# A change to a kernel

A Trainium2 kernel in Tile for eight cores. Each change is traced through the code before it is run; then its result is given, and at the end why.

## The inputs

From the reference program:

~~~python
D_MODEL = 2048
BATCH = 1
SEQ = 256
DEPTH = 2
N_MIXERS = 2
N_META = 16
BLOCK = 128
WINDOW = 128
A_HEAD_DIM = 64
A_Q_HEADS = D_MODEL // A_HEAD_DIM
A_KV_HEADS = A_Q_HEADS // 8
A_GROUP = A_Q_HEADS // A_KV_HEADS
A_WIDTH = A_Q_HEADS * A_HEAD_DIM
A_KV_WIDTH = A_KV_HEADS * A_HEAD_DIM
A_IN = 2 * A_WIDTH + 2 * A_KV_WIDTH
B_HEAD_DIM = 128
B_HEADS = D_MODEL // B_HEAD_DIM
B_WIDTH = B_HEADS * B_HEAD_DIM
B_IN = 4 * B_WIDTH
B_PAD = BLOCK - N_META
N_BUCKETS = 32
MAX_DISTANCE = 128
N_A_LAYERS = (DEPTH + 1) // 2
N_B_LAYERS = DEPTH // 2
DEEPNORM_ALPHA = (2.0 * DEPTH) ** 0.25
DEEPNORM_BETA = (8.0 * DEPTH) ** -0.25
LN_EPS = 1e-5
NEG = -1e30
kernel_name = "hybrid_swa_sink_stickbreak_deepnorm"
_drawn_inputs = setup_float32
def setup_float32(seed: int = 0) -> dict:
    key = jax.random.key(0)
    ks = jax.random.split(key, 10)
    f32 = jnp.float32
    nrm = jax.random.normal
    x = nrm(ks[0], (BATCH, SEQ, D_MODEL), f32)
    meta_tokens = nrm(ks[1], (N_META, D_MODEL), f32)
    rel_bias = 0.5 * nrm(ks[2], (N_BUCKETS, A_Q_HEADS), f32)
    w_in_a = nrm(ks[3], (N_A_LAYERS, D_MODEL, A_IN), f32) * D_MODEL ** -0.5
    sinks_a = 0.5 * nrm(ks[4], (N_A_LAYERS, A_Q_HEADS), f32)
    w_out_a = nrm(ks[5], (N_A_LAYERS, A_WIDTH, D_MODEL), f32) * (A_WIDTH ** -0.5 * DEEPNORM_BETA)
    w_in_b = nrm(ks[6], (N_B_LAYERS, D_MODEL, B_IN), f32) * D_MODEL ** -0.5
    w_out_b = nrm(ks[7], (N_B_LAYERS, B_WIDTH, D_MODEL), f32) * (B_WIDTH ** -0.5 * DEEPNORM_BETA)
    ln_g = 1.0 + 0.02 * nrm(ks[8], (DEPTH, D_MODEL), f32)
    ln_b = 0.02 * nrm(ks[9], (DEPTH, D_MODEL), f32)
    return {"x": x, "meta_tokens": meta_tokens, "rel_bias": rel_bias,
            "w_in_a": w_in_a, "sinks_a": sinks_a, "w_out_a": w_out_a,
            "w_in_b": w_in_b, "w_out_b": w_out_b, "ln_g": ln_g, "ln_b": ln_b}
def setup_float32(seed=0):
    import zlib
    import numpy as np
    out = dict(_drawn_inputs(seed))
    spreads = {}
    factors = {'rel_bias': 3.276, 'sinks_a': 35.307}
    for name, (base, spread) in spreads.items():
        noise = np.random.default_rng([zlib.crc32(name.encode()), seed]).standard_normal(out[name].shape)
        drawn = base * np.exp(spread * noise) if base else spread * noise
        out[name] = __import__('jax').numpy.asarray(drawn.astype(out[name].dtype))
    for name, factor in factors.items():
        out[name] = (out[name] * factor).astype(out[name].dtype)
    return out
def setup_inputs():
    return {k: jnp.asarray(v).astype(jnp.bfloat16) for k, v in setup_float32(0).items()}
~~~

## The kernel

This version passes the check below.

~~~python
import math
from contextlib import ExitStack
import numpy as np
import ml_dtypes
from concourse import mybir
import concourse.bass as bass
BF = mybir.dt.bfloat16
F32 = mybir.dt.float32
ACT = mybir.ActivationFunctionType
ALU = mybir.AluOpType
AX = mybir.AxisListType
NEG = -1e30
L = 272
ALPHA = (2.0 * 2) ** 0.25
EPS = 1e-5
GROUPS = [list(range(8))]
bf16 = ml_dtypes.bfloat16
def input_shard_spec():
    C = ("core_a", "core_b", "hbm")
    return {
        "w_out_a": (None, None, C),
        "w_out_b": (None, None, C),
        "sinks_a": (None, C),
        "rel_bias": (None, C),
        "ln_g": (None, C),
        "ln_b": (None, C),
    }
def _bucket(d):
    if d < 16:
        return d
    v = np.float32(np.log(np.float32(d) / np.float32(16)))
    v = np.float32(v / np.float32(math.log(128 / 16)))
    return min(16 + int(np.float32(v * np.float32(16))), 31)
def _consts():
    c = np.zeros((128, 960), np.float32)
    i = np.arange(128)
    j = np.arange(16)
    c[i, i] = 1.0
    c[i, 128 + 127 - i] = 1.0
    c[j, 256 + 15 - j] = 1.0
    c[:, 288:416] = -(i[:, None] >= i[None, :]).astype(np.float32)
    c[:, 416:544] = -1.0
    tri = np.where(i[:, None] >= i[None, :], NEG, 0.0)
    m = np.zeros((128, 416), np.float32)
    m[:, 0:256] = np.where(i[:, None] >= 16 + np.arange(256)[None, :], NEG, 0.0)
    m[:, 256:384] = tri
    m[:, 400:416] = NEG
    m[0:16, 400:416] = tri[0:16, 0:16]
    c[:, 544:960] = m
    oh = np.zeros((33, 400), np.float32)
    for x in range(400):
        d = 127 - (x - 144)
        if 0 <= d < 128:
            oh[_bucket(d), x] = 1.0
        else:
            oh[32, x] = 1.0
    return c.astype(bf16), oh.astype(bf16)
def kernel(tc, ins, outs):
    nc = tc.nc
    cst, onehot = _consts()
    cst_d = nc.inline_tensor(cst, name="cst_tab")
    oh_d = nc.inline_tensor(onehot, name="onehot_tab")
    x, meta = ins["x"][0], ins["meta_tokens"]
    wa, wb = ins["w_in_a"][0], ins["w_in_b"][0]
    out = outs[0]
    SYNC = mybir.DependencyInfo(mybir.DependencyClass.Sync, mybir.DependencyReason.DATA)
    def after(later, earlier):
        tc.add_manual_dep(later.ins, earlier.ins.name, SYNC, reason="keep the DMA engines for the exchange")
    with ExitStack() as es:
        sb = es.enter_context(tc.sbuf_pool(name="sb", bufs=1))
        ps = es.enter_context(tc.psum_pool(name="ps", bufs=1))
        dr = es.enter_context(tc.tile_pool(name="dr", bufs=1, space=bass.MemoryType.DRAM))
        def T(shape, dt, name):
            return sb.tile(shape, dt, name=name)
        def bank(i, shape, dt, name):
            return ps.tile(shape, dt, name=name, tag=f"bank{i}")
        def mm(o_, l_, r_, start=False, stop=False):
            nc.tensor.matmul(o_, l_, r_, start=start, stop=stop)
        def mmx(o_, l_, r_, start=False, stop=False):
            nc.tensor.matmul(o_, l_, r_, start=start, stop=stop, skip_group_check=True)
        def warm(n, src, b, name, cols=256):
            j = bank(b, [128, cols], F32, name)
            for _ in range(n):
                mm(j[:], src[:, 0:128], src[:, 0:cols], start=True, stop=True)
        es.enter_context(tc.manual_schedule(engines={mybir.EngineType.SP, mybir.EngineType.Pool, mybir.EngineType.PE, mybir.EngineType.Activation, mybir.EngineType.DVE}))
        X = T([128, 2, 2048], BF, "X")
        xv = x.rearrange("(t p) d -> p t d", p=128)
        idt = T([128, 288], BF, "idt")
        XM = T([128, 256], BF, "XM")
        relx = T([33, 4], BF, "relx")
        oh = T([33, 400], BF, "oh")
        uv = T([4, 400], BF, "uv")
        scr = dr.tile([4, 400], BF, name="scr")
        sink4 = T([128, 4], BF, "sink4")
        rel31 = T([128, 4], BF, "rel31")
        b1 = T([128, 4, 256], BF, "b1")
        b2 = T([128, 4, 272], BF, "b2")
        KD = T([128, 2, L], BF, "KD")
        gl = T([128, 2, 2], BF, "gl")
        nc.gpsimd.dma_start(out=rel31[:], in_=ins["rel_bias"][31].partition_broadcast(128))
        nc.gpsimd.dma_start(out=sink4[:], in_=ins["sinks_a"][0].partition_broadcast(128))
        nc.gpsimd.memset(b2[:], 0.0)
        nc.vector.memset(relx[32:33, :], NEG)
        nc.scalar.dma_start(out=relx[0:32, :], in_=ins["rel_bias"][:, :])
        nc.scalar.dma_start(out=oh[:], in_=oh_d[:, :])
        nc.scalar.dma_start(out=idt[:], in_=cst_d[:, 0:288])
        nc.scalar.dma_start(out=XM[:], in_=meta.rearrange("t (c f) -> c t f", c=8))
        def load_x(c):
            nc.sync.dma_start(out=X[:, :, 512 * c:512 * c + 512], in_=xv[:, :, 512 * c:512 * c + 512])
        load_x(0)
        load_x(1)
        nc.scalar.preload_act_table_set("exp_and_others")
        pid = nc.sync.partition_id()
        pid_act = nc.scalar.partition_id()
        wz = T([128, 512], BF, "wz")
        nc.vector.memset(wz[:], 0.0)
        warm(7, wz, 7, "warm0", 512)
        OA = [T([128, 8, L], BF, f"OA{t}") for t in range(2)]
        RA = [T([128, 8, 274], BF, f"RA{f}") for f in range(2)]
        SA = T([8, 2, L], F32, "SA")
        OB0 = T([128, 8, 256], BF, "OB_0")
        OB1 = [T([128, 8, 128], BF, f"OB_1{tt}") for tt in range(2)]
        SA2 = [T([128, 8, 6], F32, f"SA2_{tt}") for tt in range(2)]
        FIN = [T([128, 8, 256], BF, f"FIN{tt}") for tt in range(2)]
        shared = [t_[:] for t_ in (*OA, *RA, SA, OB0, *OB1, *SA2, *FIN)]
        cc = es.enter_context(tc.collective(replica_groups=GROUPS, shared_outs=shared, sems=len(shared)))
        free = list(cc.sems)
        def gather(dst, src, pat="R p f -> S p R f"):
            sem = free.pop(0)
            n = cc.remote_dma_broadcast_einops(dst[:], src, remote_sem=sem, repeat=pat)
            trig = cc.last_trigger
            cc.wait_inc(sem, n, acquire=[dst[:]])
            return trig
        cs = T([128, 672], BF, "cs")
        ident = idt[:, 0:128]
        antiJ = idt[:, 128:256]
        J16 = idt[:, 256:288]
        negU = cs[:, 0:128]
        neg1 = cs[:, 128:256]
        maskB = cs[:, 256:672]
        WKV = T([128, 16, 128], BF, "WKV")
        WQ = T([128, 16, 256], BF, "WQ")
        WG = T([128, 16, 256], BF, "WG")
        wav = wa.rearrange("(k p) n -> p k n", p=128)
        def load_kv(a, b):
            ks = slice(a, b)
            nc.sync.dma_start(out=WKV[:, ks, 0:64], in_=wav[:, ks, bass.ds(kvoff + 2048, 64)])
            nc.sync.dma_start(out=WKV[:, ks, 64:128], in_=wav[:, ks, bass.ds(kvoff + 2304, 64)])
        def load_q(k0, k1):
            nc.sync.dma_start(out=WQ[:, k0:k1, :], in_=wav[:, k0:k1, bass.ds(pid * 256, 256)])
        kvoff = (pid // 2) * 64
        load_kv(0, 4)
        load_q(0, 4)
        load_kv(4, 8)
        load_q(4, 8)
        load_x(2)
        load_x(3)
        load_kv(8, 12)
        load_q(8, 12)
        load_kv(12, 16)
        WOA = T([128, 16, 256], BF, "WOA")
        WB = T([128, 4, 16, 256], BF, "WB")
        WOB = T([128, 16, 256], BF, "WOB")
        wbv = wb.rearrange("(k p) (g n) -> p k g n", p=128, g=4)
        g2 = T([128, 2, 256], BF, "g2")
        def load_wb(g, a, b):
            ks = slice(4 * a, 4 * b)
            return nc.sync.dma_start(out=WB[:, g, ks], in_=wbv[:, ks, g, bass.ds(pid * 256, 256)])
        sc = scr[:]
        def toep(off, np_, nj):
            return bass.AP(tensor=sc.tensor, offset=sc.offset + off, ap=[[1, np_], [400, 4], [1, nj]])
        sk = T([128, 9], F32, "sk")
        nsk = T([128, 9], F32, "nsk")
        onesb = T([128, 1], BF, "onesb")
        ones8 = T([8, 128], BF, "ones8")
        epst = T([128, 1], F32, "epst")
        glf = T([128, 2, 2], F32, "glf")
        mine2 = T([128, 2, 274], BF, "mine2")
        ag = T([128, 2, 2], F32, "ag")
        nc.gpsimd.memset(KD[64:128, 0, :], 0.0)
        nc.gpsimd.memset(KD[0:64, 1, :], 0.0)
        nc.gpsimd.memset(onesb[:], 1.0)
        nc.gpsimd.memset(ones8[:], 1.0)
        nc.gpsimd.memset(epst[:], EPS)
        nc.gpsimd.tensor_copy(sk[:, 0:4], sink4[:])
        nc.gpsimd.tensor_copy(sk[:, 5:9], sink4[:])
        for h in range(4):
            nc.gpsimd.tensor_copy(sk[32 * h:32 * h + 32, 4:5], sink4[32 * h:32 * h + 32, h:h + 1])
        nc.gpsimd.tensor_scalar(nsk[:], sk[:], -1.0, None, ALU.mult)
        HT = T([128, 16, L], BF, "HT")
        def flip(k2):
            pt = bank(3 + k2 % 2, [128, 2, 256], BF, "pt%d" % (k2 % 2))
            for kk in range(2):
                fs = slice(256 * k2 + 128 * kk, 256 * k2 + 128 * kk + 128)
                for tt in range(2):
                    nc.tensor.transpose(pt[:, kk, 128 * tt:128 * tt + 128], X[:, tt, fs], ident)
            if k2 % 2 == 0:
                nc.scalar.copy(HT[:, 2 * k2:2 * k2 + 2, 16:272], pt[:])
            else:
                nc.vector.tensor_copy(HT[:, 2 * k2:2 * k2 + 2, 16:272], pt[:])
        hv = HT[:].rearrange("p (c j) t -> p j c t", j=2)
        pu = bank(5, [4, 400], F32, "pu")
        mm(pu[:], relx[:], oh[:], start=True, stop=True)
        nc.vector.tensor_copy(uv[:], pu[:])
        nc.gpsimd.dma_start(out=scr[:], in_=uv[:])
        nc.gpsimd.dma_start(out=gl[:, 0, :], in_=ins["ln_g"][0].rearrange("(f p) -> p f", p=128))
        nc.gpsimd.dma_start(out=gl[:, 1, :], in_=ins["ln_b"][0].rearrange("(f p) -> p f", p=128))
        nc.sync.dma_start(out=b1[:], in_=toep(16, 128, 256))
        nc.sync.dma_start(out=b2[0:16], in_=toep(0, 16, 272))
        load_q(12, 14)
        load_q(14, 16)
        for c in range(2):
            ks = slice(8 * c, 8 * c + 8)
            nc.sync.dma_start(out=WG[:, ks, :], in_=wav[:, ks, bass.ds(pid * 256 + 2560, 256)])
        nc.sync.dma_start(out=WOA[:], in_=ins["w_out_a"][0].rearrange("(k p) n -> p k n", p=128))
        load_wb(1, 0, 2)
        load_wb(1, 2, 4)
        nc.sync.dma_start(out=cs[:], in_=cst_d[:, 288:960])
        load_wb(0, 0, 1)
        nc.gpsimd.tensor_copy(b1[:, :, 0:16], rel31[:].unsqueeze(2).to_broadcast([128, 4, 16]))
        nc.gpsimd.tensor_copy(b2[0:16, :, 0:16], rel31[0:16].unsqueeze(2).to_broadcast([16, 4, 16]))
        flip(0)
        flip(1)
        for j in range(2):
            ptm = bank(6 + j, [128, 8, 16], BF, f"ptm{j}")
            nc.tensor.transpose(ptm[:].rearrange("p c t -> p (c t)"), XM[:, 128 * j:128 * j + 128], ident)
            nc.vector.tensor_copy(hv[:, j, :, 0:16], ptm[:])
        flip(2)
        flip(3)
        S0 = bank(5, [128, 4, 128], F32, "S0")
        S1 = [bank(6, [128, 2, 256], F32, "S1a"), bank(7, [128, 2, 256], F32, "S1b")]
        akv = bank(0, [128, L], F32, "akv")
        aq = [bank(1, [128, L], F32, "aq0"), bank(2, [128, L], F32, "aq1")]
        def kv(k):
            mm(akv[:], WKV[:, k, :], HT[:, k, :], start=(k == 0), stop=(k == 15))
        def qq(k, j):
            mm(aq[j][:], WQ[:, k, 128 * j:128 * j + 128], HT[:, k, :], start=(k == 0), stop=(k == 15))
        def kvs(a, b):
            for k in range(a, b):
                kv(k)
        def qqs(a, b):
            for j in range(2):
                for k in range(a, b):
                    qq(k, j)
        kvs(0, 4)
        qqs(0, 4)
        kvs(4, 8)
        qqs(4, 6)
        flip(4)
        flip(5)
        qqs(6, 8)
        flip(6)
        flip(7)
        kvs(8, 12)
        qqs(8, 12)
        kvs(12, 16)
        qqs(12, 14)
        mmx(S0[:], antiJ, b1[:, :, 128:256], start=True)
        for p in range(2):
            mmx(S1[p][:], antiJ, b1[:, 2 * p:2 * p + 2, :], start=True)
        qqs(14, 16)
        VT = T([128, L], BF, "VT")
        QT = T([128, 2, L], BF, "QT")
        nc.vector.tensor_copy(KD[0:64, 0, :], akv[0:64, :])
        nc.vector.tensor_copy(KD[64:128, 1, :], akv[0:64, :])
        nc.scalar.mul(QT[:, 0, :], aq[0][:], 0.125)
        nc.vector.tensor_scalar(QT[:, 1, :], aq[1][:], 0.125, None, ALU.mult)
        nc.vector.tensor_copy(VT[:], akv[:])
        for h in range(4):
            mmx(S0[:, h, :], QT[:, h // 2, 0:128], KD[:, h % 2, 0:128], stop=(h == 3))
        S2 = bank(3, [128, L], F32, "S2")
        for h in range(4):
            mmx(S2[32 * h:32 * h + 32, :], J16, b2[:, h, :], start=True)
            mmx(S2[32 * h:32 * h + 16, :], QT[:, h // 2, 256:272], KD[:, h % 2, :], stop=True)
        for p in range(2):
            for hh in range(2):
                mmx(S1[p][:, hh, :], QT[:, p, 128:256], KD[:, hh, 0:256], stop=(hh == 1))
        V = T([128, 3, 64], BF, "V")
        pv = bank(4, [128, 3, 128], BF, "pv")
        nc.tensor.transpose(pv[:, 0, :], VT[:, 0:128], ident)
        nc.tensor.transpose(pv[:, 1, :], VT[:, 128:256], ident)
        nc.tensor.transpose(pv[0:16, 2, :], VT[:, 256:272], ident)
        mx = T([128, 9], F32, "mx")
        nm = T([128, 9], F32, "nm")
        den = T([128, 9], F32, "den")
        esk = T([128, 9], F32, "esk")
        P0 = T([128, 4, 128], BF, "P0")
        P1 = T([128, 4, 256], BF, "P1")
        P2 = T([128, L], BF, "P2")
        units = {"0a": (S0[:, 0:2, :], [P0[:, h, :] for h in (0, 1)], 0, 2),
                 "0b": (S0[:, 2:4, :], [P0[:, h, :] for h in (2, 3)], 2, 4),
                 "2": (S2[:].unsqueeze(1), [P2[:]], 4, 5),
                 "1a": (S1[0][:], [P1[:, h, :] for h in range(0, 2)], 5, 7),
                 "1b": (S1[1][:], [P1[:, h, :] for h in range(2, 4)], 7, 9)}
        def rowmax(u):
            S, P, a, b = units[u]
            nc.vector.tensor_reduce(mx[:, a:b], S, AX.X, ALU.max)
            nc.vector.scalar_tensor_tensor(nm[:, a:b], mx[:, a:b], -1.0, nsk[:, a:b], ALU.mult, ALU.min)
        def exps(u):
            S, P, a, b = units[u]
            for i, p_ in enumerate(P):
                nc.scalar.activation(p_, S[:, i, :], ACT.Exp, bias=nm[:, a + i:a + i + 1], accum_out=den[:, a + i:a + i + 1])
        def sinks(a, b):
            nc.gpsimd.tensor_tensor(esk[:, a:b], sk[:, a:b], nm[:, a:b], ALU.add)
            nc.scalar.activation(esk[:, a:b], esk[:, a:b], ACT.Exp)
        def recip(a, b):
            nc.vector.tensor_tensor(den[:, a:b], den[:, a:b], esk[:, a:b], ALU.add)
            nc.vector.reciprocal(den[:, a:b], den[:, a:b])
        def norm(u):
            S, P, a, b = units[u]
            for i, p_ in enumerate(P):
                nc.vector.tensor_scalar(p_, p_, den[:, a + i:a + i + 1], None, ALU.mult)
        aG = [bank(1, [128, L], F32, "ag0"), bank(2, [128, L], F32, "ag1")]
        EG = T([128, 2, L], F32, "EG")
        SG = T([128, 2, L], F32, "SG")
        def gate_a(t, k0, k1):
            for k in range(k0, k1):
                mm(aG[t][:], WG[:, k, 128 * t:128 * t + 128], HT[:, k, :], start=(k == 0), stop=(k == 15))
        def tanh_a(t):
            return nc.scalar.activation(EG[:, t, :], aG[t][:], ACT.Tanh, scale=0.5)
        def silu_a(t):
            nc.vector.scalar_tensor_tensor(SG[:, t, :], EG[:, t, :], 1.0, aG[t][:], ALU.add, ALU.mult)
        PT0 = T([128, 4, L], BF, "PT0")
        PT1 = T([128, 4, 144], BF, "PT1")
        PT2 = T([16, 4, 16], BF, "PT2")
        p0t = bank(0, [128, 4, 128], BF, "p0t")
        p2t = bank(4, [128, 3, 128], BF, "p2t")
        ptb = [bank(5, [128, 2, 256], BF, "ptb0"), bank(3, [128, 2, 256], BF, "ptb1")]
        O = [bank(6, [128, L], F32, "O0"), bank(7, [128, L], F32, "O1")]
        mine1 = [T([128, L], BF, f"mine1_{t}") for t in range(2)]
        v2 = lambda ap: ap.rearrange("p (h i) -> p h i", h=4)[:, :, 0:16]
        def flip_p1(p):
            for hh in range(2):
                h = 2 * p + hh
                nc.tensor.transpose(ptb[p][:, hh, 0:128], P1[:, h, 0:128], ident)
                nc.tensor.transpose(ptb[p][:, hh, 128:256], P1[:, h, 128:256], ident)
            cp = nc.scalar.copy if p else nc.vector.tensor_copy
            cp(PT0[:, 2 * p:2 * p + 2, 128:256], ptb[p][:, :, 0:128])
            cp(PT1[:, 2 * p:2 * p + 2, 0:128], ptb[p][:, :, 128:256])
        def pv_a(p):
            for hh in range(2):
                h = 2 * p + hh
                hp = slice(64 * hh, 64 * hh + 64)
                mmx(O[p][hp, :], V[:, 0, :], PT0[:, h, :], start=True)
                mmx(O[p][hp, 128:272], V[:, 1, :], PT1[:, h, :])
                mmx(O[p][hp, 256:272], V[0:16, 2, :], PT2[:, h, :], stop=True)
        def out_a(p):
            return nc.vector.scalar_tensor_tensor(mine1[p][:], O[p][:], 0.5, SG[:, p, :], ALU.mult, ALU.mult)
        rowmax("0a")
        rowmax("0b")
        exps("0a")
        exps("0b")
        gate_a(0, 0, 16)
        rowmax("2")
        sinks(0, 4)
        exps("2")
        rowmax("1a")
        exps("1a")
        rowmax("1b")
        sinks(4, 9)
        exps("1b")
        nc.gpsimd.tensor_copy(glf[:], gl[:])
        nc.gpsimd.tensor_copy(mine2[:, :, 272:273], gl[:, 0, :].unsqueeze(2))
        nc.gpsimd.tensor_copy(mine2[:, :, 273:274], gl[:, 1, :].unsqueeze(2))
        nc.gpsimd.tensor_scalar(ag[:], glf[:], ALPHA, None, ALU.mult)
        recip(0, 4)
        norm("0a")
        norm("0b")
        gate_a(1, 0, 2)
        for h in range(4):
            nc.tensor.transpose(p0t[:, h, :], P0[:, h, :], ident)
        nc.scalar.copy(V[:, 0:2, :], pv[:, 0:2, 64:128])
        nc.scalar.copy(V[0:16, 2, :], pv[0:16, 2, 64:128])
        nc.scalar.copy(PT0[:, :, 0:128], p0t[:])
        recip(4, 7)
        norm("2")
        norm("1a")
        gate_a(1, 2, 6)
        nc.tensor.transpose(p2t[:, 0, :], P2[:, 0:128], ident)
        nc.tensor.transpose(p2t[:, 1, :], P2[:, 128:256], ident)
        nc.tensor.transpose(p2t[0:16, 2, :], P2[:, 256:272], ident)
        recip(7, 9)
        norm("1b")
        nc.scalar.copy(PT0[:, :, 256:272], v2(p2t[:, 0, :]))
        nc.scalar.copy(PT1[:, :, 128:144], v2(p2t[:, 1, :]))
        nc.scalar.copy(PT2[:], v2(p2t[0:16, 2, :]))
        flip_p1(0)
        tanh_a(0)
        gate_a(1, 6, 11)
        silu_a(0)
        flip_p1(1)
        pv_a(0)
        m1 = [out_a(0)]
        gate_a(1, 11, 16)
        last_tanh = tanh_a(1)
        silu_a(1)
        pv_a(1)
        m1.append(out_a(1))
        warm(9, P1[:].rearrange("p h k -> p (h k)"), 5, "warm1")
        for t in range(2):
            trig = gather(OA[t], mine1[t][:])
        after(load_wb(0, 1, 3), m1[1])
        load_wb(0, 3, 4)
        load_wb(3, 0, 1)
        tab = nc.scalar.preload_act_table_set("natural_log_exp_and_others")
        after(tab, last_tanh)
        after(tab, m1[1])
        HS = T([128, 2, L], F32, "HS")
        HG = T([128, 2, L], F32, "HG")
        hs = HT[:, bass.ds(pid_act * 2, 2), :]
        nc.scalar.mul(HS[:], hs, ALPHA)
        for f in range(2):
            nc.scalar.mul(HG[:, f, :], HS[:, f, :], glf[:, 0, f:f + 1])
        Y = [bank(3, [128, L], F32, "Y0"), bank(4, [128, L], F32, "Y1")]
        for t in range(2):
            for f in range(2):
                for R in range(8):
                    mm(Y[f][:], WOA[:, 2 * R + t, 128 * f:128 * f + 128], OA[t][:, R, :],
                       start=(t == 0 and R == 0), stop=(t == 1 and R == 7))
        Rr = T([128, 2, L], F32, "Rr")
        Rb = T([128, 2, L], BF, "Rb")
        Rq = T([128, 2, L], BF, "Rq")
        st = [bank(6, [1, L], F32, "st0"), bank(7, [1, L], F32, "st1")]
        mstat = T([1, 2, L], F32, "mstat")
        m2 = []
        for f in range(2):
            m2.append(nc.vector.scalar_tensor_tensor(mine2[:, f, 0:L], Y[f][:], glf[:, 0, f:f + 1], HG[:, f, :], ALU.mult, ALU.add))
            nc.vector.tensor_tensor(Rr[:, f, :], Y[f][:], HS[:, f, :], ALU.add)
            nc.scalar.activation(Rq[:, f, :], Rr[:, f, :], ACT.Square)
            nc.vector.tensor_copy(Rb[:, f, :], Rr[:, f, :])
        warm(3, mine2[:, 1, :], 5, "warm2a")
        for f in range(2):
            mm(st[0][:], onesb[:], Rb[:, f, :], start=(f == 0), stop=(f == 1))
            mm(st[1][:], onesb[:], Rq[:, f, :], start=(f == 0), stop=(f == 1))
        nc.vector.tensor_copy(mstat[:, 0, :], st[0][:])
        ms = nc.scalar.copy(mstat[:, 1, :], st[1][:])
        for f in range(2):
            gather(RA[f], mine2[:, f, :])
        trig = gather(SA, mstat[:], "R p a f -> S (R p) a f")
        after(load_wb(3, 1, 4), ms)
        load_wb(2, 0, 2)
        load_wb(2, 2, 4)
        nc.sync.dma_start(out=WOB[:], in_=ins["w_out_b"][0].rearrange("(k p) n -> p k n", p=128))
        nc.sync.dma_start(out=g2[:, 0, :], in_=ins["ln_g"][1].partition_broadcast(128))
        nc.sync.dma_start(out=g2[:, 1, :], in_=ins["ln_b"][1].partition_broadcast(128))
        pb = [bank(0, [128, L], F32, "pb0"), bank(1, [128, L], F32, "pb1")]
        mu = T([128, L], F32, "mu")
        msq = T([128, L], F32, "msq")
        var = T([128, L], F32, "var")
        rstd = T([128, L], F32, "rstd")
        BQ = T([128, 2, 256], BF, "BQ")
        BK = T([128, 2, L], BF, "BK")
        BVT = T([128, 2, L], BF, "BVT")
        BG = T([128, 2, 256], F32, "BG")
        BV = T([128, 2, 3, 128], BF, "BV")
        gbs = T([128, 8, 2], F32, "gbs")
        H1 = T([128, 2, L], BF, "H1")
        hu = T([128, 2, L], F32, "hu")
        QS = 128.0 ** -0.5
        zt = {}
        def zb(ti, g, t, bk, a=0, b=16):
            lo = 16 if g in (0, 3) else 0
            N = L - lo
            if a == 0:
                zt[ti] = (bank(bk, [128, N + 2], F32, f"z{ti}"), g, t, lo, N)
            z = zt[ti][0]
            for i in range(a, b):
                f, R = i // 8, i % 8
                mm(z[:], WB[:, g, 2 * R + f, 128 * t:128 * t + 128], RA[f][:, R, lo:274], start=(i == 0), stop=(i == 15))
        def stats():
            for s in range(2):
                mm(pb[s][:], ones8[:], SH[:, s, :], start=True)
                mm(pb[s][:], ones8[:], SL[:, s, :], stop=True)
            nc.vector.tensor_scalar(mu[:], pb[0][:], 1.0 / 2048, None, ALU.mult)
            nc.scalar.activation(msq[:], pb[0][:], ACT.Square, scale=1.0 / 2048)
            nc.vector.scalar_tensor_tensor(var[:], pb[1][:], 1.0 / 2048, msq[:], ALU.mult, ALU.subtract)
            nc.vector.tensor_scalar(var[:], var[:], 0.0, EPS, ALU.max, ALU.add)
            nc.scalar.activation(var[:], var[:], ACT.Ln)
            nc.scalar.activation(rstd[:], var[:], ACT.Exp, scale=-0.5)
        tt1 = {}
        def evac1(ti):
            z, g, t, lo, N = zt[ti]
            sc_ = QS if g == 0 else 1.0
            t1 = tt1[ti] = T([128, L], F32, f"t1_{ti % 3}")
            nc.vector.scalar_tensor_tensor(t1[:, 0:N], mu[:, lo:], z[:, N:N + 1], z[:, 0:N], ALU.mult, ALU.subtract)
            nc.vector.tensor_scalar(gbs[:, ti, :], z[:, N:N + 2], sc_, None, ALU.mult)
        def evac2(ti):
            z, g, t, lo, N = zt[ti]
            sc_ = QS if g == 0 else 1.0
            t1 = tt1[ti]
            nc.vector.tensor_tensor(t1[:, 0:N], t1[:, 0:N], rstd[:, lo:], ALU.mult)
            dst = {0: BQ, 1: BK, 2: BVT, 3: BG}[g][:, t, :]
            nc.scalar.activation(dst, t1[:, 0:N], ACT.Identity, bias=gbs[:, ti, 1:2], scale=-sc_)
        def evac(ti):
            evac1(ti)
            evac2(ti)
        SBK, OBK = {}, {}
        sps, ws = {}, {}
        def vflip(h, bk):
            pvb = bank(bk, [128, 3, 128], BF, f"pvb{h}")
            nc.tensor.transpose(pvb[:, 0, :], BVT[:, h, 0:128], ident)
            nc.tensor.transpose(pvb[:, 1, :], BVT[:, h, 128:256], ident)
            nc.tensor.transpose(pvb[0:16, 2, :], BVT[:, h, 256:272], ident)
            nc.vector.tensor_copy(BV[:, h, 0:2], pvb[:, 0:2])
            nc.vector.tensor_copy(BV[0:16, h, 2], pvb[0:16, 2])
        eB = [T([128, 416], F32, f"eB{h}") for h in range(2)]
        def mask(h, bk):
            S = SBK[h] = bank(bk, [128, 416], F32, f"SB{h}")
            mmx(S[:], ident, maskB, start=True)
        def scores(h):
            S = SBK[h]
            mmx(S[:, 0:256], BK[:, h, 0:128], BQ[:, h, :])
            mmx(S[:, 256:400], BK[:, h, 128:256], BQ[:, h, 112:256])
            mmx(S[0:16, 400:416], BK[:, h, 256:272], BQ[:, h, 240:256], stop=True)
        def softplus1(h):
            nc.vector.tensor_scalar(eB[h][:], SBK[h][:], 30.0, None, ALU.min)
            nc.scalar.activation(eB[h][:], eB[h][:], ACT.Exp)
            nc.scalar.activation(eB[h][:], eB[h][:], ACT.Ln, bias=1.0)
        def softplus2(h):
            sp = sps[h] = T([128, 416], BF, f"spB{h}")
            nc.vector.tensor_tensor(sp[:], SBK[h][:], eB[h][:], ALU.max)
        def weights(h):
            S, sp = SBK[h], sps[h]
            w = ws[h] = T([128, 416], BF, f"wB{h}")
            mmx(S[:, 0:256], negU, sp[:, 0:256])
            mmx(S[:, 256:400], negU, sp[:, 256:400])
            mmx(S[:, 112:256], neg1, sp[:, 256:400])
            mmx(S[:, 240:256], neg1[0:16, :], sp[0:16, 400:416])
            mmx(S[:, 384:400], neg1[0:16, :], sp[0:16, 400:416])
            mmx(S[0:16, 400:416], negU[0:16, 0:16], sp[0:16, 400:416], stop=True)
        def wexp(h):
            nc.scalar.activation(ws[h][:], SBK[h][:], ACT.Exp)
        def outs_b(h, bk):
            w = ws[h]
            o = OBK[h] = bank(bk, [128, 256], F32, f"OB{h}")
            mmx(o[:], BV[:, h, 0, :], w[:, 0:256], start=True)
            mmx(o[:, 112:256], BV[:, h, 1, :], w[:, 256:400])
            mmx(o[:, 240:256], BV[0:16, h, 2, :], w[0:16, 400:416], stop=True)
        mine3 = [T([128, 256], BF, f"mine3_{h}") for h in range(2)]
        eg = [T([128, 256], F32, f"eg{h}") for h in range(2)]
        def gate1(h):
            nc.vector.tensor_scalar(eg[h][:], BG[:, h, :], -1.0, 80.0, ALU.mult, ALU.min)
            nc.scalar.activation(eg[h][:], eg[h][:], ACT.Exp)
        def gate2(h):
            nc.scalar.activation(eg[h][:], eg[h][:], ACT.Ln, bias=1.0)
            nc.scalar.activation(eg[h][:], eg[h][:], ACT.Exp, scale=-1.0)
        def gate3(h):
            nc.vector.tensor_tensor(BG[:, h, :], BG[:, h, :], eg[h][:], ALU.mult)
        def ship(h):
            return nc.vector.tensor_tensor(mine3[h][:], OBK[h][:], BG[:, h, :], ALU.mult)
        SH = T([8, 2, L], BF, "SH")
        SL = T([8, 2, L], BF, "SL")
        nc.vector.tensor_copy(SH[:], SA[:])
        nc.vector.tensor_tensor(SL[:], SA[:], SH[:], ALU.subtract)
        zb(0, 1, 0, 2)
        stats()
        evac1(0)
        zb(1, 0, 0, 3)
        evac1(1)
        evac2(0)
        evac2(1)
        mask(0, 5)
        zb(2, 1, 1, 4)
        scores(0)
        softplus1(0)
        evac(2)
        zb(3, 0, 1, 6)
        softplus2(0)
        evac(3)
        for f in range(2):
            nc.gpsimd.tensor_tensor(hu[:, f, :], Rr[:, f, :], mu[:], ALU.subtract)
            nc.gpsimd.tensor_tensor(hu[:, f, :], hu[:, f, :], rstd[:], ALU.mult)
            nc.gpsimd.tensor_scalar(H1[:, f, :], hu[:, f, :], ag[:, 0, f:f + 1], ag[:, 1, f:f + 1], ALU.mult, ALU.add)
        mask(1, 0)
        zb(4, 3, 0, 7, 0, 4)
        weights(0)
        wexp(0)
        zb(4, 3, 0, 7, 4, 12)
        scores(1)
        softplus1(1)
        zb(4, 3, 0, 7, 12, 16)
        evac(4)
        softplus2(1)
        zb(5, 2, 0, 2, 0, 8)
        weights(1)
        wexp(1)
        gate1(0)
        zb(5, 2, 0, 2, 8, 16)
        gate2(0)
        evac(5)
        gate3(0)
        zb(6, 3, 1, 3, 0, 12)
        vflip(0, 1)
        zb(6, 3, 1, 3, 12, 16)
        outs_b(0, 4)
        ship(0)
        gather(OB0, mine3[0][:])
        evac(6)
        z7 = [bank(7, [128, 130], F32, "z7a"), bank(2, [128, 144], F32, "z7b")]
        def zb7(p, a, b):
            cols = slice(144, 274) if p == 0 else slice(0, 144)
            for i in range(a, b):
                f, R = i // 8, i % 8
                mm(z7[p][:], WB[:, 2, 2 * R + f, 128:256], RA[f][:, R, cols], start=(i == 0), stop=(i == 15))
        t7 = [T([128, 144], F32, f"t7_{p}") for p in range(2)]
        def evac7(p):
            N, lo = ((128, 144), (144, 0))[p]
            nc.vector.scalar_tensor_tensor(t7[p][:, 0:N], mu[:, lo:lo + N], gbs[:, 7, 0:1], z7[p][:, 0:N], ALU.mult, ALU.subtract)
            nc.vector.tensor_tensor(t7[p][:, 0:N], t7[p][:, 0:N], rstd[:, lo:lo + N], ALU.mult)
            nc.scalar.activation(BVT[:, 1, lo:lo + N], t7[p][:, 0:N], ACT.Identity, bias=gbs[:, 7, 1:2], scale=-1.0)
        zb7(0, 0, 16)
        gate1(1)
        gate2(1)
        nc.vector.tensor_copy(gbs[:, 7, :], z7[0][:, 128:130])
        zb7(1, 0, 16)
        evac7(0)
        evac7(1)
        gate3(1)
        y2 = [bank(5, [128, 256], F32, "y2_0"), bank(3, [128, 256], F32, "y2_1")]
        for tt in range(2):
            for f in range(2):
                mmx(y2[tt][:, 128 * f:128 * f + 128], H1[:, f, 16 + 128 * tt:144 + 128 * tt], ident, start=(f == 0))
        def proj(h, tt, R):
            mmx(y2[tt][:], OB1[tt][:, R, :] if h else OB0[:, R, 128 * tt:128 * tt + 128], WOB[:, 2 * R + h, :], stop=(h == 1 and R == 7))
        for R in range(7):
            proj(0, 0, R)
        vflip(1, 1)
        for R in range(7, 8):
            proj(0, 0, R)
        for R in range(2):
            proj(0, 1, R)
        outs_b(1, 6)
        for R in range(2, 8):
            proj(0, 1, R)
        for tt in range(2):
            ts = slice(128 * tt, 128 * tt + 128)
            nc.vector.tensor_tensor(mine3[1][:, ts], OBK[1][:, ts], BG[:, 1, ts], ALU.mult)
            gather(OB1[tt], mine3[1][:, ts])
        warm(7, mine3[1], 0, "warm3")
        for tt in range(2):
            for R in range(8):
                proj(1, tt, R)
        bst = [T([128, 6], F32, f"bst{tt}") for tt in range(2)]
        mv = T([128, 2, 2], F32, "mv")
        rs = T([128, 2], F32, "rs")
        tn = T([128, 2, 256], F32, "tn")
        mine4 = [T([128, 256], BF, f"mine4_{tt}") for tt in range(2)]
        for tt in range(2):
            nc.vector.bn_stats(bst[tt][:], y2[tt][:])
            gather(SA2[tt], bst[tt][:])
        for tt in range(2):
            nc.vector.bn_aggr(mv[:, tt, :], SA2[tt][:])
            nc.scalar.activation(rs[:, tt:tt + 1], mv[:, tt, 1:2], ACT.Ln, bias=epst[:])
            nc.scalar.activation(rs[:, tt:tt + 1], rs[:, tt:tt + 1], ACT.Exp, scale=-0.5)
            nc.vector.scalar_tensor_tensor(tn[:, tt, :], y2[tt][:], mv[:, tt, 0:1], g2[:, 0, :], ALU.subtract, ALU.mult)
            nc.vector.scalar_tensor_tensor(mine4[tt][:], tn[:, tt, :], rs[:, tt:tt + 1], g2[:, 1, :], ALU.mult, ALU.add)
            gather(FIN[tt], mine4[tt][:])
        for tt in range(2):
            nc.sync.dma_start(out=out[0, 128 * tt:128 * tt + 128, :], in_=FIN[tt][:].rearrange("p r f -> p (r f)"))
~~~

## The check

Each version is built for the chip and then run in the instruction-level simulator with its race detector on. The run must end, and the outputs must be finite and agree with the reference within bounds. A version can fail by a data race, a semaphore race, a deadlock, NaN or inf, wrong values, a read of memory that it has not written, or a refusal by the build. The simulator fills memory that was never written with NaN and refuses most reads of bytes that still belong to an earlier tile. Tile gives a tile its slot at its first write; tiles of one tag take their slots in the order in which the code first writes them, while other ready work may be reordered; a deadlock over slots is found when the kernel is built.

## Change 1, to the kernel above

~~~diff
--- before.py
+++ after.py
@@ -97,24 +97,24 @@
         b2 = T([128, 4, 272], BF, "b2")
         KD = T([128, 2, L], BF, "KD")
         gl = T([128, 2, 2], BF, "gl")
+        pid = nc.sync.partition_id()
+        nc.gpsimd.dma_start(out=relx[0:32, :], in_=ins["rel_bias"][:, :])
+        nc.gpsimd.dma_start(out=oh[:], in_=oh_d[:, :])
         nc.gpsimd.dma_start(out=rel31[:], in_=ins["rel_bias"][31].partition_broadcast(128))
         nc.gpsimd.dma_start(out=sink4[:], in_=ins["sinks_a"][0].partition_broadcast(128))
         nc.gpsimd.memset(b2[:], 0.0)
         nc.vector.memset(relx[32:33, :], NEG)
-        nc.scalar.dma_start(out=relx[0:32, :], in_=ins["rel_bias"][:, :])
-        nc.scalar.dma_start(out=oh[:], in_=oh_d[:, :])
+        nc.scalar.dma_start(out=X[:, :, 0:512], in_=xv[:, :, 0:512])
         nc.scalar.dma_start(out=idt[:], in_=cst_d[:, 0:288])
+        nc.scalar.dma_start(out=X[:, :, 512:1024], in_=xv[:, :, 512:1024])
         nc.scalar.dma_start(out=XM[:], in_=meta.rearrange("t (c f) -> c t f", c=8))
         def load_x(c):
             nc.sync.dma_start(out=X[:, :, 512 * c:512 * c + 512], in_=xv[:, :, 512 * c:512 * c + 512])
-        load_x(0)
-        load_x(1)
         nc.scalar.preload_act_table_set("exp_and_others")
-        pid = nc.sync.partition_id()
         pid_act = nc.scalar.partition_id()
         wz = T([128, 512], BF, "wz")
         nc.vector.memset(wz[:], 0.0)
-        warm(7, wz, 7, "warm0", 512)
+        warm(6, wz, 7, "warm0", 512)
         OA = [T([128, 8, L], BF, f"OA{t}") for t in range(2)]
         RA = [T([128, 8, 274], BF, f"RA{f}") for f in range(2)]
         SA = T([8, 2, L], F32, "SA")
@@ -123,14 +123,13 @@
         SA2 = [T([128, 8, 6], F32, f"SA2_{tt}") for tt in range(2)]
         FIN = [T([128, 8, 256], BF, f"FIN{tt}") for tt in range(2)]
         shared = [t_[:] for t_ in (*OA, *RA, SA, OB0, *OB1, *SA2, *FIN)]
-        cc = es.enter_context(tc.collective(replica_groups=GROUPS, shared_outs=shared, sems=len(shared)))
+        cc = es.enter_context(tc.collective(replica_groups=GROUPS, shared_outs=shared, sems=len(shared) + 1))
         free = list(cc.sems)
-        def gather(dst, src, pat="R p f -> S p R f"):
+        def gather(dst, src, pat="R p f -> S p R f", hp=slice(0, 128)):
             sem = free.pop(0)
-            n = cc.remote_dma_broadcast_einops(dst[:], src, remote_sem=sem, repeat=pat)
-            trig = cc.last_trigger
-            cc.wait_inc(sem, n, acquire=[dst[:]])
-            return trig
+            d = dst[hp] if hp != slice(0, 128) else dst[:]
+            n = cc.remote_dma_broadcast_einops(d, src, remote_sem=sem, repeat=pat)
+            cc.wait_inc(sem, n, acquire=[d])
         cs = T([128, 672], BF, "cs")
         ident = idt[:, 0:128]
         antiJ = idt[:, 128:256]
@@ -182,10 +181,10 @@
         nc.gpsimd.memset(onesb[:], 1.0)
         nc.gpsimd.memset(ones8[:], 1.0)
         nc.gpsimd.memset(epst[:], EPS)
-        nc.gpsimd.tensor_copy(sk[:, 0:4], sink4[:])
-        nc.gpsimd.tensor_copy(sk[:, 5:9], sink4[:])
+        for a, b in ((0, 0), (3, 0), (5, 2), (7, 2)):
+            nc.gpsimd.tensor_copy(sk[:, a:a + 2], sink4[:, b:b + 2])
         for h in range(4):
-            nc.gpsimd.tensor_copy(sk[32 * h:32 * h + 32, 4:5], sink4[32 * h:32 * h + 32, h:h + 1])
+            nc.gpsimd.tensor_copy(sk[32 * h:32 * h + 32, 2:3], sink4[32 * h:32 * h + 32, h:h + 1])
         nc.gpsimd.tensor_scalar(nsk[:], sk[:], -1.0, None, ALU.mult)
         HT = T([128, 16, L], BF, "HT")
         def flip(k2):
@@ -254,11 +253,11 @@
         kvs(8, 12)
         qqs(8, 12)
         kvs(12, 16)
+        mmx(S0[:], antiJ, b1[:, :, 128:256], start=True)
         qqs(12, 14)
-        mmx(S0[:], antiJ, b1[:, :, 128:256], start=True)
+        qqs(14, 16)
         for p in range(2):
             mmx(S1[p][:], antiJ, b1[:, 2 * p:2 * p + 2, :], start=True)
-        qqs(14, 16)
         VT = T([128, L], BF, "VT")
         QT = T([128, 2, L], BF, "QT")
         nc.vector.tensor_copy(KD[0:64, 0, :], akv[0:64, :])
@@ -288,9 +287,9 @@
         P1 = T([128, 4, 256], BF, "P1")
         P2 = T([128, L], BF, "P2")
         units = {"0a": (S0[:, 0:2, :], [P0[:, h, :] for h in (0, 1)], 0, 2),
-                 "0b": (S0[:, 2:4, :], [P0[:, h, :] for h in (2, 3)], 2, 4),
-                 "2": (S2[:].unsqueeze(1), [P2[:]], 4, 5),
-                 "1a": (S1[0][:], [P1[:, h, :] for h in range(0, 2)], 5, 7),
+                 "0b": (S0[:, 2:4, :], [P0[:, h, :] for h in (2, 3)], 5, 7),
+                 "2": (S2[:].unsqueeze(1), [P2[:]], 2, 3),
+                 "1a": (S1[0][:], [P1[:, h, :] for h in range(0, 2)], 3, 5),
                  "1b": (S1[1][:], [P1[:, h, :] for h in range(2, 4)], 7, 9)}
         def rowmax(u):
             S, P, a, b = units[u]
@@ -326,91 +325,92 @@
         p0t = bank(0, [128, 4, 128], BF, "p0t")
         p2t = bank(4, [128, 3, 128], BF, "p2t")
         ptb = [bank(5, [128, 2, 256], BF, "ptb0"), bank(3, [128, 2, 256], BF, "ptb1")]
-        O = [bank(6, [128, L], F32, "O0"), bank(7, [128, L], F32, "O1")]
+        O = [bank(6, [128, L], F32, "O0"), bank(7, [64, L], F32, "O1a"), bank(0, [128, L], F32, "O1b")]
         mine1 = [T([128, L], BF, f"mine1_{t}") for t in range(2)]
         v2 = lambda ap: ap.rearrange("p (h i) -> p h i", h=4)[:, :, 0:16]
+        def flip_p0(p):
+            for h in (2 * p, 2 * p + 1):
+                nc.tensor.transpose(p0t[:, h, :], P0[:, h, :], ident)
         def flip_p1(p):
             for hh in range(2):
                 h = 2 * p + hh
                 nc.tensor.transpose(ptb[p][:, hh, 0:128], P1[:, h, 0:128], ident)
-                nc.tensor.transpose(ptb[p][:, hh, 128:256], P1[:, h, 128:256], ident)
+            nc.tensor.transpose(ptb[p][:, hh, 128:256], P1[:, h, 128:256], ident)
             cp = nc.scalar.copy if p else nc.vector.tensor_copy
             cp(PT0[:, 2 * p:2 * p + 2, 128:256], ptb[p][:, :, 0:128])
             cp(PT1[:, 2 * p:2 * p + 2, 0:128], ptb[p][:, :, 128:256])
-        def pv_a(p):
-            for hh in range(2):
-                h = 2 * p + hh
-                hp = slice(64 * hh, 64 * hh + 64)
-                mmx(O[p][hp, :], V[:, 0, :], PT0[:, h, :], start=True)
-                mmx(O[p][hp, 128:272], V[:, 1, :], PT1[:, h, :])
-                mmx(O[p][hp, 256:272], V[0:16, 2, :], PT2[:, h, :], stop=True)
-        def out_a(p):
-            return nc.vector.scalar_tensor_tensor(mine1[p][:], O[p][:], 0.5, SG[:, p, :], ALU.mult, ALU.mult)
+        def pv_a(o, h):
+            nc_o = o[64 * (h % 2):64 * (h % 2) + 64]
+            mmx(nc_o[:, 0:272], V[:, 0, :], PT0[:, h, :], start=True)
+            mmx(nc_o[:, 128:272], V[:, 1, :], PT1[:, h, :])
+            mmx(nc_o[:, 256:272], V[0:16, 2, :], PT2[:, h, :], stop=True)
+        def out_a(o, t, hp):
+            return nc.vector.scalar_tensor_tensor(mine1[t][hp], o[hp], 0.5, SG[hp, t, :], ALU.mult, ALU.mult)
         rowmax("0a")
-        rowmax("0b")
         exps("0a")
-        exps("0b")
-        gate_a(0, 0, 16)
         rowmax("2")
-        sinks(0, 4)
         exps("2")
         rowmax("1a")
         exps("1a")
+        sinks(0, 5)
+        nc.scalar.copy(V[:, 0:2, :], pv[:, 0:2, 64:128])
+        nc.scalar.copy(V[0:16, 2, :], pv[0:16, 2, 64:128])
+        gate_a(0, 0, 16)
+        rowmax("0b")
         rowmax("1b")
-        sinks(4, 9)
-        exps("1b")
+        exps("0b")
         nc.gpsimd.tensor_copy(glf[:], gl[:])
         nc.gpsimd.tensor_copy(mine2[:, :, 272:273], gl[:, 0, :].unsqueeze(2))
         nc.gpsimd.tensor_copy(mine2[:, :, 273:274], gl[:, 1, :].unsqueeze(2))
         nc.gpsimd.tensor_scalar(ag[:], glf[:], ALPHA, None, ALU.mult)
-        recip(0, 4)
+        recip(0, 5)
         norm("0a")
-        norm("0b")
-        gate_a(1, 0, 2)
-        for h in range(4):
-            nc.tensor.transpose(p0t[:, h, :], P0[:, h, :], ident)
-        nc.scalar.copy(V[:, 0:2, :], pv[:, 0:2, 64:128])
-        nc.scalar.copy(V[0:16, 2, :], pv[0:16, 2, 64:128])
-        nc.scalar.copy(PT0[:, :, 0:128], p0t[:])
-        recip(4, 7)
         norm("2")
         norm("1a")
-        gate_a(1, 2, 6)
+        flip_p0(0)
+        nc.scalar.copy(PT0[:, 0:2, 0:128], p0t[:, 0:2])
         nc.tensor.transpose(p2t[:, 0, :], P2[:, 0:128], ident)
         nc.tensor.transpose(p2t[:, 1, :], P2[:, 128:256], ident)
         nc.tensor.transpose(p2t[0:16, 2, :], P2[:, 256:272], ident)
-        recip(7, 9)
-        norm("1b")
         nc.scalar.copy(PT0[:, :, 256:272], v2(p2t[:, 0, :]))
         nc.scalar.copy(PT1[:, :, 128:144], v2(p2t[:, 1, :]))
         nc.scalar.copy(PT2[:], v2(p2t[0:16, 2, :]))
         flip_p1(0)
+        exps("1b")
+        sinks(5, 9)
         tanh_a(0)
-        gate_a(1, 6, 11)
+        gate_a(1, 0, 4)
         silu_a(0)
+        recip(5, 9)
+        norm("0b")
+        norm("1b")
+        pv_a(O[0], 0)
+        pv_a(O[0], 1)
+        m1 = [out_a(O[0], 0, slice(0, 128))]
+        gate_a(1, 4, 8)
+        flip_p0(1)
+        nc.scalar.copy(PT0[:, 2:4, 0:128], p0t[:, 2:4])
         flip_p1(1)
-        pv_a(0)
-        m1 = [out_a(0)]
-        gate_a(1, 11, 16)
+        gate_a(1, 8, 16)
         last_tanh = tanh_a(1)
         silu_a(1)
-        pv_a(1)
-        m1.append(out_a(1))
-        warm(9, P1[:].rearrange("p h k -> p (h k)"), 5, "warm1")
-        for t in range(2):
-            trig = gather(OA[t], mine1[t][:])
-        after(load_wb(0, 1, 3), m1[1])
+        for hh in range(2):
+            pv_a(O[1 + hh], 2 + hh)
+            m1.append(out_a(O[1 + hh], 1, slice(64 * hh, 64 * hh + 64)))
+        gather(OA[0], mine1[0][:])
+        for hh in range(2):
+            hp = slice(64 * hh, 64 * hh + 64)
+            gather(OA[1], mine1[1][hp], hp=hp)
+        after(load_wb(0, 1, 3), m1[2])
         load_wb(0, 3, 4)
-        load_wb(3, 0, 1)
-        tab = nc.scalar.preload_act_table_set("natural_log_exp_and_others")
-        after(tab, last_tanh)
-        after(tab, m1[1])
         HS = T([128, 2, L], F32, "HS")
         HG = T([128, 2, L], F32, "HG")
         hs = HT[:, bass.ds(pid_act * 2, 2), :]
         nc.scalar.mul(HS[:], hs, ALPHA)
         for f in range(2):
             nc.scalar.mul(HG[:, f, :], HS[:, f, :], glf[:, 0, f:f + 1])
+        tab = nc.scalar.preload_act_table_set("natural_log_exp_and_others")
+        after(tab, last_tanh)
         Y = [bank(3, [128, L], F32, "Y0"), bank(4, [128, L], F32, "Y1")]
         for t in range(2):
             for f in range(2):
@@ -436,8 +436,9 @@
         ms = nc.scalar.copy(mstat[:, 1, :], st[1][:])
         for f in range(2):
             gather(RA[f], mine2[:, f, :])
-        trig = gather(SA, mstat[:], "R p a f -> S (R p) a f")
-        after(load_wb(3, 1, 4), ms)
+        gather(SA, mstat[:], "R p a f -> S (R p) a f")
+        after(load_wb(3, 0, 2), ms)
+        load_wb(3, 2, 4)
         load_wb(2, 0, 2)
         load_wb(2, 2, 4)
         nc.sync.dma_start(out=WOB[:], in_=ins["w_out_b"][0].rearrange("(k p) n -> p k n", p=128))
~~~

### Trace

1. The hunks in order.
 - Prologue: the `relx` and `oh` loads go to the Pool queue, the first two `X` chunks to the Activation queue, `pid` moves up, and `warm0` runs 6 times.
 - Collective: `sems=len(shared) + 1`; `gather` gains `hp` and a slice `d`.
 - `sk` columns are re-laid with the "2" unit in column 2.
 - The `S0` and `S1` bias matmuls (banks 5, 6, 7) move around `qqs`.
 - `units` column ranges change.
 - The attention A tail: `O` becomes three tiles in banks 6, 7, 0; `flip_p0` is new; `flip_p1`, `pv_a`, `out_a` and the order of work change; `warm1` goes; `OA[1]` is gathered in two halves.
 - The table preload moves after `HG`, losing its dependency on `m1[1]`.
 - `load_wb(3, ...)` is split as 0..2 and 2..4.

2. Prologue. Is any input lost? `X[:, :, 0:512]` and `X[:, :, 512:1024]` are loaded on the Activation queue, while `load_x(2)` and `load_x(3)` remain. All 2048 columns are written. `relx[0:32]` comes from DMA and row 32 from the DVE memset, before `mm(pu[:], relx[:], oh[:])`. `pid` is defined before `load_q`. These are DMAs between DRAM and SBUF from legal queues, and Tile supplies the waits. Closed.

3. Semaphores. Gathers by count: `OA[0]` 1, `OA[1]` halves 2, `RA` 2, `SA` 1, `OB0` 1, `OB1` 2, `SA2` 2, `FIN` 2, which is 13. `shared` holds 2+2+1+1+2+2+2 = 12, and 12 + 1 = 13. `free.pop(0)` never runs dry and each gather has its own semaphore. The halves write `OA[1][0:64]` and `OA[1][64:128]`, disjoint, and each is acquired by its own wait. Nothing used the dropped `trig` return value.

4. Column layout. Does `sk` match `units`? Copies (0,0), (3,0), (5,2), (7,2) give columns 0:2 heads 0,1; 3:5 heads 0,1; 5:7 heads 2,3; 7:9 heads 2,3. Column 2 takes head h in partitions 32h..32h+31. The units are "0a" 0:2, "2" 2:3, "1a" 3:5, "0b" 5:7, "1b" 7:9. Each agrees. `sinks(0, 5)` follows `exps` for 0a, 2, 1a, so columns 0..4 of `nm` and `den` exist; `sinks(5, 9)` follows `exps("0b")` and `exps("1b")`. Closed.

5. Bias matmuls. `S0` still starts in bank 5 after `pu` has been read; `S1` still starts in banks 6 and 7 after `ptm`, and both before the score matmuls that accumulate without `start`. Closed.

6. Slots in the attention tail. Do the tags cycle?
 - Bank 0: `akv`, `p0t`, `O1b`, then `pb0`. `p0t` is last read by the copy into `PT0[:, 2:4, 0:128]`, which precedes the first `O1b` matmul; that copy waits only on `flip_p0(1)`.
 - Bank 5: `S0` is last read by `exps("0b")`, which Activation issues before anything that needs `ptb0`.
 - Bank 7: `S1b` is last read by `exps("1b")`, and `O1a` comes after `flip_p1(1)`.
 - Bank 3: `S2` is finished by `exps("2")` before `ptb1`, and `Y0` comes later.
 - Bank 4: `pv` is read by the two `V` copies before `p2t`.
 
 On DVE, `recip(0, 5)` waits on the Pool add and Activation exponent of `sinks(0, 5)`, neither of which waits on DVE work further down. No cycle appears.

7. Output split. `pv_a(O[1], 2)` writes `o[0:64]` of the 64-partition `O1a`; `pv_a(O[2], 3)` writes `o[64:128]` of `O1b`. `out_a` reads exactly those halves, with `SG[hp, 1, :]` on the same partitions. Each head has its `start` matmul over all 272 columns, then columns 128:272 and 256:272. Legal and fully written.

8. `flip_p0`. p=0 transposes heads 0, 1 and p=1 heads 2, 3, and the copies take `p0t[:, 0:2]` and `p0t[:, 2:4]`. Every byte read was written. Closed.

9. `flip_p1`. The first transpose is inside `for hh in range(2)`: `nc.tensor.transpose(ptb[p][:, hh, 0:128], P1[:, h, 0:128], ident)`. The second, `nc.tensor.transpose(ptb[p][:, hh, 128:256], P1[:, h, 128:256], ident)`, now stands at the indentation of `for`, so it runs once, after the loop, with hh=1 and h=2p+1. For p=0 the writes are:
 - hh=0: `ptb0[:, 0, 0:128]`;
 - hh=1: `ptb0[:, 1, 0:128]`;
 - after the loop: `ptb0[:, 1, 128:256]` from head 1.
 
 Nothing writes `ptb0[:, 0, 128:256]`, bytes 256..511 of each partition's tile row.

10. Does anything read those bytes? `cp(PT1[:, 2 * p:2 * p + 2, 0:128], ptb[p][:, :, 128:256])` takes both values of the middle index, so it reads bytes 256..511 as well as 768..1023. Could another writer fill them? The names `ptb0` and `ptb1` occur only in `flip_p1`. The bank was earlier `S0`, a [128, 4, 128] fp32 tile covering all 2048 bytes, so the unwritten range still holds `S0`'s data. The Trainium skill's PSUM page describes the transpose as writing the slots of its output; even its two-slot word rule cannot reach 128 unwritten columns. For p=1, head 2's half of `ptb1` is missing in the same way, over bytes left by `S2`, whose 272 fp32 columns take 1088 bytes and so cover 256..511.

11. Remaining places. The table preload stays after the last Tanh by `after(tab, last_tanh)` and sits in Activation order before the next Square; the intervening multiplications need no change of data. `m1[2]` exists, since `m1` has three entries. The `WB` chunks for groups 0, 1, 2, 3 cover all 16 k slices. Removing `warm1` leaves bank 5 with `ptb0` and then `warm2a`, and takes away no data.

12. Weighing. One fault stands, certain on every schedule: the DVE copy in `flip_p1(0)` reads 256 bytes per partition of `ptb0` that this tile never wrote and that still belong to `S0`. It is met before head 0's wrong values could reach an output, and no cycle or race was found ahead of it. The forecast is a refused read of unwritten or stale memory at that copy.

Verdict before the run: it reads memory that it has not written, or goes out of bounds (chance of passing: 2 in 100).

### Result

The version read memory that it had not written, or went out of bounds.

~~~text
concourse.bass_interp.WorkerFailure: Worker process crashed during simulation: 1 (exit code 1), 2 (exit code 1), 3 (exit code 1), 4 (exit code 1), 5 (exit code 1), 6 (exit code 1), 7 (exit code 1), 8 (exit code 1)
Worker 1 raised RuntimeError: Attempt to read data for psum tensor ptb0_375 (id: 25) accessed memory that's potentially conflicting with
- S0_249 (line 76, id: 9)
(The other workers' errors are in this exception's `raised`, and on stderr.)
~~~

## Trying a fix

Steps 9 and 10 found this fault. The message's `ptb0_375` (id 25) is `ptb[0]`, read by the copy into `PT1`; `S0_249` (line 76, id 9) is bank 5's earlier tile. The dedented transpose must return to the `hh` loop, which also mends `ptb1`.

~~~diff
--- before.py
+++ after.py
@@ -336,5 +336,5 @@
                 h = 2 * p + hh
                 nc.tensor.transpose(ptb[p][:, hh, 0:128], P1[:, h, 0:128], ident)
-            nc.tensor.transpose(ptb[p][:, hh, 128:256], P1[:, h, 128:256], ident)
+                nc.tensor.transpose(ptb[p][:, hh, 128:256], P1[:, h, 128:256], ident)
             cp = nc.scalar.copy if p else nc.vector.tensor_copy
             cp(PT0[:, 2 * p:2 * p + 2, 128:256], ptb[p][:, :, 0:128])
~~~

Each call of `flip_p1` then writes all four 128-column blocks of its tile, so both copies read only written bytes. No tile, tag or semaphore is added. The first fault stopped the run before the two half gathers of `OA[1]` and the three `O` tiles were proved; their 13 semaphores, disjoint partitions and bank order agree with the code, so the remaining risk is small. Chance of passing: 88 in 100.

The patched version passed the check.

The pass confirms that the re-indented transpose, run once for each head, writes all that the copies into `PT1` read, in `ptb0` and `ptb1` alike; the patched version was not run on a chip. The patch cures the fault, adds no wait or dependency by hand, and takes back only the dedent of that one line. The 13 semaphores named before the run serve all the gathers; the two halves of `OA[1]` take two of them. The half gathers of `OA[1]`, the split `O` tiles and the moved table preload passed only together, so no hunk is proven alone. The code shows no other place to mend.

## Why change 1 failed

The deciding rule is the check's stated refusal to read bytes that still belong to an earlier tile. Before the change these lines were protected because both transposes stood inside the loop over `hh`, so each call wrote both halves of both heads before the copies read them.

A chip would be harmed, though this was not run there: by the code, `S0`'s old bits would reach `PT1[:, 0, 0:128]`, which `pv_a` multiplies for head 0.

The trace in hindsight. The forecast was right. Step 9 decided it by running the loop and finding the unwritten block; step 10 tied that range to `S0`.

A statement in step 10 is false: "The names `ptb0` and `ptb1` occur only in `flip_p1`". Both names stand in the list `ptb = [bank(5, ...` outside that function, which uses `ptb[p]`. The conclusion survives, since only `flip_p1` writes the tiles.

The recounts hold: 13 gathers, 12 shared tiles, 2048 and 1088 bytes.

The failing run confirms the `ptb0` conflict and stopped there. The matching gap in `ptb1` for head 2 was never reported by a run; the same re-indented line closes it in the patched version. That version's pass also bears out the trace's finding of no fault in the table preload and the 13 semaphores, as parts of the whole.

To carry over. When an edit changes how often, or with which indices, a tile is written, list the slices that are written and compare them with every slice that is read afterwards. This holds for any tile in SBUF or PSUM, since bytes that the tile did not write are either unwritten or left by an earlier tile.
